# A change to a kernel

A Trainium2 kernel in Tile. Each change is traced through the code before it is run; then its result is given, and at the end why.

## The inputs

From the reference program:

~~~python
D_MODEL = 1024
BATCH = 1
SEQ = 512
DEPTH = 1
DEC_BATCH = 8
DEC_SEQ = 1
PAST_LEN = 4096
PAGE_SIZE = 128
MIX_WIDTH = D_MODEL
N_HEADS = 8
QK_NOPE = 64
QK_ROPE = 32
V_DIM = 64
MLA_WIDTH = N_HEADS * V_DIM
Q_RANK = D_MODEL // 4
KV_RANK = D_MODEL // 8
CHUNK = 128
N_CG = 8
CG_WIDTH = MIX_WIDTH - MLA_WIDTH
CG_DIM = CG_WIDTH // N_CG
D_FF = 2816
CONV_W = 3
PLE_DIM = 256
ROPE_THETA = 10000.0
EPS = 1e-6
Q_BLOCK = 128
SCALE = (QK_NOPE + QK_ROPE) ** -0.5
OFF_KV = Q_RANK
OFF_KR = Q_RANK + KV_RANK
OFF_U = OFF_KR + QK_ROPE
OFF_V = OFF_U + CG_WIDTH
IN_WIDTH = OFF_V + CG_WIDTH
kernel_name = 'hybrid_mla_chunkmlp_convffn_ple_step'
~~~

The reference program's inputs, by name, type and shape:

~~~text
x_prompt: float32 [1, 512, 1024]
x_sample: float32 [8, 1, 1024]
cache_ckv: float32 [1, 320, 128, 128]
cache_krope: float32 [1, 320, 128, 32]
state_conv: float32 [1, 8, 2, 5632]
page_table: int32 [8, 32]
p_prompt: float32 [1, 1, 512, 256]
p_sample: float32 [1, 8, 1, 256]
attn_norm_w: float32 [1, 1024]
w_in: float32 [1, 1024, 1440]
q_norm_w: float32 [1, 256]
w_uq: float32 [1, 256, 768]
q_nope_norm_w: float32 [1, 64]
q_rope_norm_w: float32 [1, 32]
kv_norm_w: float32 [1, 128]
k_rope_norm_w: float32 [1, 32]
w_uk: float32 [1, 128, 8, 64]
k_nope_norm_w: float32 [1, 64]
w_uv: float32 [1, 128, 8, 64]
w_s: float32 [1, 8, 128, 128]
b_s: float32 [1, 8, 128]
w_o: float32 [1, 1024, 1024]
ffn_norm_w: float32 [1, 1024]
w_ff_in: float32 [1, 1024, 5632]
conv_w: float32 [1, 3, 5632]
conv_b: float32 [1, 5632]
w_ff_out: float32 [1, 2816, 1024]
ple_norm_w: float32 [1, 1024]
w_ple_gate: float32 [1, 1024, 1024]
w_ple_proj: float32 [1, 256, 1024]
ple_post_norm_w: float32 [1, 1024]
~~~

## The kernel

This version passes the check below. Parts that the changes do not touch are left out, as marked.

~~~python
from contextlib import ExitStack
import concourse.bass as bass
import concourse.tile as tile
from concourse import mybir
from concourse._compat import with_exitstack
F32 = mybir.dt.float32
F32R = mybir.dt.float32r
BF16 = mybir.dt.bfloat16
I32 = mybir.dt.int32
U32 = mybir.dt.uint32
AF = mybir.ActivationFunctionType
ALU = mybir.AluOpType
AX = mybir.AxisListType
PSUM = bass.MemoryType.PSUM
D = 1024
T = 512
B = 8
NT = T + B
HT = NT // 2
DN = 64
DR = 32
DQ = DN + DR
R = 128
NPG = 32
NPOOL = 320
PAGE = 128
CGW = 512
NFF = 22
SCALE = float(DQ) ** -0.5
EPS = 1e-6
NCONST = 1389
NEG = -1.0e30
NU = 20
NW = 9
NWR = 3
NG = 10
NAT = 8
KRQ = 2
EF = 3
PF = 2
@with_exitstack
def trunk_step(ctx: ExitStack, tc: tile.TileContext, I, O):
    nc = tc.nc
    cp = ctx.enter_context(tc.tile_pool(name="cp", bufs=1))
    up = ctx.enter_context(tc.tile_pool(name="up", bufs=1))
    pmm = ctx.enter_context(tc.tile_pool(name="pmm", bufs=3, space=PSUM))
    pms = ctx.enter_context(tc.tile_pool(name="pms", bufs=2, space=PSUM))
    uid = [0]
    def nm(s):
        uid[0] += 1
        return f"{s}_{uid[0]}"
    def U(dt=F32):
        return up.tile([128, 1040], dt, tag="U", name=nm("u"), bufs=NU)
    def W(dt=F32):
        return up.tile([128, 1024], dt, tag="W", name=nm("w"), bufs=NW)
    def WR(dt=F32):
        return up.tile([128, 1024], dt, tag="WR", name=nm("wr"), bufs=NWR)
    def G(dt=F32):
        return up.tile([128, 520], dt, tag="G", name=nm("g"), bufs=NG)
    def A(dt=F32):
        return up.tile([128, 520], dt, tag="A", name=nm("a"), bufs=NAT)
    def Q(dt=F32):
        return up.tile([128, 512], dt, tag="sq", name=nm("sq"), bufs=3)
    def S(w=16, dt=F32):
        return up.tile([128, w], dt, tag=f"s{w}", name=nm("s"), bufs=10 if w == 16 else 1)
    def const(shape, dt, name):
        return cp.tile(shape, dt, tag=name, name=name)
    def mm():
        return pmm.tile([128, 2, 512], F32, tag="mm", name=nm("mm"))
    def ms():
        return pms.tile([128, 512], F32, tag="ms", name=nm("ms"))
    def u3(t, a, b):
        return t[:, 0:a * b].rearrange("p (a b) -> p a b", a=a)
    def pair(n, dt=F32):
        return [u3(U(dt), 2, NT) for _ in range(n)]
    g_at = const([128, 8], F32, "g_at")
    nc.sync.dma_start(g_at, I["g_at"])
    cst = const([128, NCONST], F32, "cst")
    off = [0]
    def take(n):
        off[0] += n
        return cst[:, off[0] - n:off[0]]
    g_ff, g_pl, g_po, g_q = take(8), take(8), take(8), take(2)
    g_kv, g_kr, g_qr = take(128), take(32), take(32)
    pid = take(1)
    g_qn, g_kn = take(1), take(1)
    rope_t = take(320).rearrange("p (t f) -> p t f", t=5)
    ident = take(128)
    trilT = take(128)
    maskf = take(128)
    cw = take(176).rearrange("p (m k) -> p m k", k=4)
    row8 = take(272)
    sel = take(8)
    sel_last = take(8)
    gqk8 = row8[:8, 0:128].rearrange("p (a d) -> p a d", a=2)
    ws8 = row8[:8, 128:144].rearrange("p (a d) -> p a d", a=2)
    eye8 = row8[:8, 144:272].rearrange("p (a d) -> p a d", a=2)
    ones = const([128, 128], F32, "ones")
    nc.vector.memset(ones, 1.0)
    inv_n = const([128, 3], F32, "inv_n")
    for i, n in enumerate((256, 128, 32)):
        nc.vector.memset(inv_n[:, i:i + 1], 1.0 / n)
    def sub(dl, src, dh, eng="v"):
        return (nc.vector if eng == "v" else nc.gpsimd).tensor_sub(dl, src, dh.bitcast(F32))
    def split(dh, dl, src, scale=None, h="a", l="v"):
        if h == "a":
            if scale is None:
                nc.scalar.copy(dh, src)
            else:
                nc.scalar.activation(dh, src, AF.Copy, scale=scale)
        else:
            nc.vector.tensor_copy(dh, src)
        if scale is None:
            sub(dl, src, dh, l)
        else:
            nc.vector.scalar_tensor_tensor(dl, src, scale, dh.bitcast(F32), op0=ALU.mult, op1=ALU.subtract)
    def mm3(out, lh, ll, rh, rl, start, stop):
        nc.tensor.matmul(out, lh, rh, start=start, stop=False)
        nc.tensor.matmul(out, lh, rl, start=False, stop=False)
        return nc.tensor.matmul(out, ll, rh, start=False, stop=stop)
    def mm_cols(out, lhsT, rhs):
        for q in range(0, 128, 32):
            r = nc.tensor.matmul(out[q:q + 32], lhsT[:, q:q + 32], rhs, start=True, stop=True, tile_position=(0, q))
        return r
    def newton(out, var, y0, t):
        nc.vector.scalar_tensor_tensor(t, var, -0.5, t, op0=ALU.mult, op1=ALU.mult)
        nc.vector.scalar_tensor_tensor(out, t, 1.5, y0, op0=ALU.add, op1=ALU.mult)
    def rsqrt_big(out, var, y0, t):
        nc.scalar.activation(y0, var, AF.Ln)
        nc.scalar.activation(y0, y0, AF.Exp, scale=-0.5)
        nc.scalar.activation(t, y0, AF.Square)
        newton(out, var, y0, t)
    def rsqrt_small(out, var, y, t):
        nc.vector.tensor_scalar(y.bitcast(I32), var.bitcast(I32), 1, None, op0=ALU.arith_shift_right)
        nc.vector.tensor_scalar(y.bitcast(I32), y.bitcast(I32), -1.0, float(0x5F3759DF), op0=ALU.mult, op1=ALU.add)
        for i in range(3):
            nc.vector.tensor_mul(t, y, y)
            newton(out if i == 2 else y, var, y, t)
    wunits = []
    wraw = []
    wsrc = {}
    wtiles = []
    def wq_add(src, w, l="v", scale=None, tile_=W, parts=1):
        cuts = [(i * w // parts, (i + 1) * w // parts) for i in range(parts)]
        wunits.append((src, l, scale or [None] * parts, tile_, cuts))
        return len(wunits) - 1
    def wload(i):
        while len(wraw) <= i:
            src, _, _, _, cuts = wunits[len(wraw)]
            wraw.append(WR())
            for a, b in cuts if len(wraw) == 1 else [(0, cuts[-1][1])]:
                nc.sync.dma_start(wraw[-1][:, a:b], src[:, a:b])
    def wget(i, ahead=3):
        while len(wtiles) < min(i + 1 + ahead, len(wunits)):
            n = len(wtiles)
            wload(n)
            _, l, scale, tile_, cuts = wunits[n]
            wh, wl = tile_(F32R), tile_(F32R)
            for (a, b), sc in zip(cuts, scale):
                split(wh[:, a:b], wl[:, a:b], wraw[n][:, a:b], scale=sc, l=l)
            wsrc[n], wraw[n] = wraw[n], None
            wtiles.append((wh, wl))
        return wtiles[i]
    k_qkr = [wq_add(I["w_qkr"][j], 832, tile_=U, parts=1 if j else 2) for j in range(4)]
    k_uq = [wq_add(I["w_uq"][j], 768, scale=[g_q[:, i:i + 1] for i in range(2)], parts=2) for j in range(2)]
    k_u = [wq_add(I["w_u"][m], 1024) for m in range(4)]
    k_v = [wq_add(I["w_v"][j], 1024) for j in range(4)]
    class Norm:
        def __init__(self):
            self.acc = None
        def add(self, src):
            q = G()
            nc.scalar.activation(q, src, AF.Square)
            if self.acc is None:
                self.acc = q
            else:
                nc.vector.tensor_add(self.acc, self.acc, q)
        def finish(self, out):
            var, y0, t = G(), G(), G()
            for b in range(2):
                bs = slice(b * HT, (b + 1) * HT)
                ps = ms()
                nc.tensor.matmul(ps[:, 0:HT], ones, self.acc[:, bs], start=True, stop=True)
                nc.vector.tensor_scalar(var[:, bs], ps[:, 0:HT], 1.0 / D, EPS, op0=ALU.mult, op1=ALU.add)
            rsqrt_big(out, var, y0, t)
    nc.scalar.preload_act_table_set("natural_log_exp_and_others")
    TOK = [(0, 128), (128, 128), (256, 128), (384, 128), (512, 8)]
    ORD = (4, 0, 1, 2, 3)
    ps = ms()
    for i in range(7):
        nc.tensor.matmul(ps[:, 0:128], ones, ones, start=True, stop=True)
    xh, xl = [], []
    zps = [mm() for _ in range(2)]
    n0 = Norm()
    wz = []
    rstd_b = const([128, NT], F32, "rstd_b")
    rtok = const([128, 5], F32, "rtok")
    nc.gpsimd.memset(rtok, 1.0)
    xs = up.tile([128, 256], F32, tag="ss", name="xs", bufs=2).rearrange("p (k t) -> p k t", k=8)
    ps4 = mm()
    def z_mm(t, j):
        if t == 4:
            for i in range(2):
                k = 2 * j + i
                q = 32 * (k % 4)
                nc.tensor.matmul(ps4[q:q + 32, 0, 0:416], xs[:, k], u3(wsrc[k_qkr[j]], 2, 416)[:, i], start=k < 4, stop=k >= 4,
                                 tile_position=(0, q))
            return
        t0, n = TOK[t]
        sl = slice(t0, t0 + n)
        wh, wl = wz[j]
        for i in range(2):
            mm3(zps[t // 2][:n, t % 2, 0:416], xh[j][:, i, sl], xl[j][:, i, sl], u3(wh, 2, 416)[:, i], u3(wl, 2, 416)[:, i],
                j == 0 and i == 0, j == 3 and i == 1)
    xr = []
    for j in range(4):
        xr.append([A(), A()])
        for i in range(2):
            nc.sync.dma_start(xr[j][i], I["xT"][j][:, i])
            if i == (j > 0):
                wload(k_qkr[j])
        if j == 1:
            nc.sync.dma_start(cst, I["cst"])
    for j in range(4):
        h_, v = pair(2, F32R)
        for i in range(2):
            g = g_at[:, 2 * j + i:2 * j + i + 1]
            nc.scalar.activation(h_[:, i], xr[j][i], AF.Copy, scale=g)
            nc.gpsimd.tensor_scalar(xs[:, 2 * j + i], xr[j][i][:, NT - 32:NT], g, None, op0=ALU.mult)
            nc.vector.scalar_tensor_tensor(v[:, i], xr[j][i], g, h_[:, i].bitcast(F32), op0=ALU.mult, op1=ALU.subtract)
        xh.append(h_)
        xl.append(v)
        wz.append(wget(k_qkr[j], 0))
        for i in range(2):
            n0.add(xr[j][i])
        xr[j] = None
        if j < 2:
            for t in ORD:
                z_mm(t, j)
    uT = [None] * 4
    def u_mm(m):
        wh, wl = wget(k_u[m], 1)
        wh, wl = u3(wh, 8, 128), u3(wl, 8, 128)
        ps = mm()
        for kt in range(8):
            j, i = kt // 2, kt % 2
            for b in range(2):
                bs = slice(b * HT, (b + 1) * HT)
                mm3(ps[:, b, 0:HT], wh[:, kt], wl[:, kt], xh[j][:, i, bs], xl[j][:, i, bs], kt == 0, kt == 7)
        uT[m] = A()
        nc.vector.tensor_mul(u3(uT[m], 2, HT), ps[:, :, 0:HT], u3(rstd_b, 2, HT))
        nc.scalar.activation(uT[m], uT[m], AF.Gelu_apprx_tanh)
    sqs = [S(), S()]
    for ssq in sqs:
        nc.gpsimd.memset(ssq, 1.0)
    zr, qlat = {}, {}
    def z_out(t):
        n = TOK[t][1]
        ssq = sqs[t in (2, 3)]
        zr[t] = G()
        if t == 4:
            nc.gpsimd.memset(zr[4][:, 0:416], 1.0)
        z = zps[t // 2][:n, t % 2, 0:416] if t < 4 else ps4[:8, 1, 0:416]
        if t == 4:
            part = Q()
            nc.scalar.copy(part[:, 0:416], ps4[:, 0, 0:416])
            nc.tensor.matmul(z, sel_last, part[:, 0:416], start=True, stop=True)
        nc.scalar.copy(zr[t][:n, 0:416], z)
        junk = Q()
        for i, (a, b) in enumerate(((0, 256), (256, 384), (384, 416))):
            k = t * 3 + i
            nc.scalar.activation(junk[:n, a:b], z[:, a:b], AF.Square, accum_out=ssq[:n, k:k + 1])
    for ts_ in ((4, 0, 1), (2, 3)):
        for t in ts_:
            for j in (2, 3):
                z_mm(t, j)
        if 4 in ts_:
            n0.finish(rstd_b)
        for t in ts_:
            z_out(t)
    ps = ms()
    for t, (t0, n) in enumerate(TOK):
        nc.tensor.matmul(ps[:n, 2 * t:2 * t + 2], rstd_b[0:1, t0:t0 + n], ones[0:1, 0:2], start=True, stop=True)
    nc.vector.tensor_copy(rtok[:, 0:4], ps[:, 0:8].rearrange("p (t a) -> p t a", a=2)[:, :, 0])
    nc.vector.tensor_copy(rtok[:8, 4:5], ps[:8, 8:9])
    rs3 = S()
    def t3(s):
        return s[:, 0:15].rearrange("p (t i) -> p t i", t=5)
    rtok3 = rtok.unsqueeze(2).to_broadcast([128, 5, 3])
    nc.vector.tensor_mul(t3(rs3), rtok3, inv_n.unsqueeze(1).to_broadcast([128, 5, 3]))
    nc.vector.tensor_mul(t3(rs3), t3(rs3), rtok3)
    wget(k_uq[1], 1)
    ctok = WR()[:, 0:640].rearrange("p (t f) -> p t f", t=5)
    cnew = const([8, 128], F32, "cnew")
    krt = const([128, 5, 32], F32, "krt")
    gq96 = const([96, 1], F32, "gq96")
    nc.vector.tensor_mul(gq96, g_qn[:96], g_kn[:96])
    nc.vector.tensor_scalar(gq96, gq96, SCALE, None, op0=ALU.mult)
    nc.vector.tensor_mul(gqk8[:, 0], gqk8[:, 0], gqk8[:, 1])
    ct = G()
    ct_h, ct_l = (up.tile([128, NT], F32R, tag="P2", name=nm("ct"), bufs=2) for _ in range(2))
    def rope_tables(dst, g):
        nc.vector.tensor_mul(dst[:, :, 0:32], rope_t[:, :, 0:32], g.unsqueeze(1).to_broadcast([128, 5, 32]))
        nc.vector.tensor_mul(dst[:, :, 32:48], rope_t[:, :, 32:48], g[:, 16:32].unsqueeze(1).to_broadcast([128, 5, 16]))
        nc.vector.tensor_mul(dst[:, :, 48:64], rope_t[:, :, 48:64], g[:, 0:16].unsqueeze(1).to_broadcast([128, 5, 16]))
    def rope(dst, src, cos, sn, a, b, eng=nc.vector):
        eng.tensor_mul(a, src, cos)
        eng.tensor_mul(b[:, :, 0:16], src[:, :, 16:32], sn[:, :, 0:16])
        eng.tensor_mul(b[:, :, 16:32], src[:, :, 0:16], sn[:, :, 16:32])
        eng.tensor_add(dst, a, b)
    rt = G()
    rt_k = rt[:, 0:320].rearrange("p (t f) -> p t f", t=5)
    rope_tables(rt_k, g_kr)
    kra = G()
    u_mm(0)
    for ts_, ssq in zip(((4, 0, 1), (2, 3)), sqs):
        y0, tt, comb = S(), S(), S()
        lo, hi = (0, 15) if 4 in ts_ else (6, 12)
        nc.vector.tensor_mul(ssq[:, lo:hi], ssq[:, lo:hi], rs3[:, lo:hi])
        nc.vector.tensor_scalar(ssq[:, lo:hi], ssq[:, lo:hi], EPS, None, op0=ALU.add)
        rsqrt_small(comb[:, lo:hi], ssq[:, lo:hi], y0[:, lo:hi], tt[:, lo:hi])
        nc.vector.tensor_mul(t3(comb)[:, lo // 3:hi // 3], t3(comb)[:, lo // 3:hi // 3],
                             rtok[:, lo // 3:hi // 3].unsqueeze(2).to_broadcast([128, (hi - lo) // 3, 3]))
        for t in ts_:
            t0, n = TOK[t]
            k = t * 3
            z = zr[t]
            nc.vector.tensor_scalar(z[:, 0:256], z[:, 0:256], comb[:, k:k + 1], None, op0=ALU.mult)
            nc.vector.scalar_tensor_tensor(ctok[:, t], z[:, 256:384], comb[:, k + 1:k + 2], g_kv, op0=ALU.mult, op1=ALU.mult)
            nc.vector.tensor_scalar(kra[:, t * 32:t * 32 + 32], z[:, 384:416], comb[:, k + 2:k + 3], None, op0=ALU.mult)
            pt_ = ms()
            for i in range(2):
                nc.tensor.transpose(pt_[:, i * 128:i * 128 + n], z[:n, i * 128:(i + 1) * 128], ident[:n, :n])
            nc.tensor.transpose(pt_[:, 256:256 + n], ctok[:n, t], ident[:n, :n])
            q = G(F32R)
            qv = q[:, 0:512].rearrange("p (a i n) -> p a i n", a=2, i=2)[:, :, :, 0:n]
            split(qv[:, 0], qv[:, 1], pt_[:, 0:256].rearrange("p (i n) -> p i n", i=2)[:, :, 0:n])
            nc.vector.tensor_copy(ct[:, t0:t0 + n], pt_[:, 256:256 + n])
            split(ct_h[:, t0:t0 + n], ct_l[:, t0:t0 + n], pt_[:, 256:256 + n])
            qlat[t] = q
    nc.gpsimd.tensor_copy(cnew, ctok[:8, 4])
    w5 = "p (t f) -> p t f"
    rope(krt, kra[:, 0:160].rearrange(w5, t=5), rt_k[:, :, 0:32], rt_k[:, :, 32:64],
         kra[:, 160:320].rearrange(w5, t=5), kra[:, 320:480].rearrange(w5, t=5))
    for nme, src in (("ckv", ctok), ("krope", krt)):
        nc.sync.dma_start(O[nme][0:T].rearrange("(t p) f -> p t f", p=128), src[:, 0:4])
        nc.sync.dma_start(O[nme][T:NT], src[:8, 4])
    wuk32 = G()
    nc.sync.dma_start(wuk32[:, 0:512], I["w_uk"])
    wukq = []
    for s in range(2):
        th, tl = (up.tile([128, 2, 260], F32R, tag="P", name=nm("wuk"), bufs=4) for _ in range(2))
        split(th[:, :, 0:256], tl[:, :, 0:256], u3(wuk32, 2, 256))
        wukq.append((th, tl))
    wuq = [wget(k_uq[j], 0) for j in range(2)]
    def h96(t, n=128):
        return t[:n, 0:768].rearrange("p (h d) -> p h d", d=DQ)
    rt = G()
    rt_q = rt[:, 0:320].rearrange("p (t f) -> p t f", t=5)
    rope_tables(rt_q, g_qr)
    qtok, ktok = {}, {}
    stg = G()
    stat, rsd, yt, yt2 = (stg[:, i * 120:i * 120 + 120].rearrange("p (t k) -> p t k", t=5) for i in range(4))
    nc.gpsimd.memset(stat, 1.0)
    for t in ORD:
        t0, n = TOK[t]
        qtok[t], ktok[t] = U(), U()
        q3, k3 = h96(qtok[t], n), h96(ktok[t], n)
        for hf in range(2):
            wh, wl = wuq[hf]
            pq = ms()
            for i in range(2):
                mm3(pq[:n, 0:384], qlat[t][:, i * 128:i * 128 + n], qlat[t][:, 256 + i * 128:256 + i * 128 + n],
                    u3(wh, 2, 384)[:, i], u3(wl, 2, 384)[:, i], i == 0, i == 1)
            hs = slice(hf * 4, hf * 4 + 4)
            nc.scalar.copy(q3[:, hs], pq[:n, 0:384].rearrange("p (h d) -> p h d", d=DQ))
            sq = Q()
            nc.scalar.activation(sq[:n, 0:384], pq[:n, 0:384], AF.Square)
            s3_ = sq[:n, 0:384].rearrange("p (h d) -> p h d", d=DQ)
            nc.vector.tensor_reduce(stat[:n, t, hf * 4:hf * 4 + 4], s3_[:, :, 0:DN], axis=AX.X, op=ALU.add)
            nc.vector.tensor_reduce(stat[:n, t, 16 + hf * 4:20 + hf * 4], s3_[:, :, DN:DQ], axis=AX.X, op=ALU.add)
        pk = ms()
        for a in range(2):
            mm3(pk[:n, a * 256:a * 256 + 256], ct_h[:, t0:t0 + n], ct_l[:, t0:t0 + n],
                wukq[0][0][:, a, 0:256], wukq[0][1][:, a, 0:256], True, True)
        nc.scalar.copy(k3[:, :, 0:DN], pk[:n].rearrange("p (h d) -> p h d", d=DN))
        sk = Q()
        nc.scalar.activation(sk[:n, 0:512], pk[:n], AF.Square)
        nc.vector.tensor_reduce(stat[:n, t, 8:16], sk[:n, 0:512].rearrange("p (h d) -> p h d", d=DN), axis=AX.X, op=ALU.add)
    u_mm(1)
    nc.vector.tensor_scalar(stat[:, :, 0:16], stat[:, :, 0:16], 1.0 / DN, EPS, op0=ALU.mult, op1=ALU.add)
    nc.vector.tensor_scalar(stat[:, :, 16:24], stat[:, :, 16:24], 1.0 / DR, EPS, op0=ALU.mult, op1=ALU.add)
    rsqrt_small(rsd, stat, yt, yt2)
    for t in ORD:
        n = TOK[t][1]
        eng = nc.gpsimd if t > 1 and t < 4 else nc.vector
        q3, k3 = h96(qtok[t], n), h96(ktok[t], n)
        eng.tensor_mul(k3[:, :, 0:DN], k3[:, :, 0:DN], rsd[:n, t, 8:16].unsqueeze(2).to_broadcast([n, 8, DN]))
        nc.scalar.copy(k3[:, :, DN:DQ], krt[:n, t:t + 1].to_broadcast([n, 8, DR]))
        eng.tensor_mul(q3[:, :, 0:DN], q3[:, :, 0:DN], rsd[:n, t, 0:8].unsqueeze(2).to_broadcast([n, 8, DN]))
        eng.tensor_mul(q3[:, :, DN:DQ], q3[:, :, DN:DQ], rsd[:n, t, 16:24].unsqueeze(2).to_broadcast([n, 8, DR]))
        ab = G()
        rope(q3[:, :, DN:DQ], q3[:, :, DN:DQ], rt_q[:n, t, 0:32].unsqueeze(1).to_broadcast([n, 8, DR]),
             rt_q[:n, t, 32:64].unsqueeze(1).to_broadcast([n, 8, DR]),
             ab[:n, 0:256].rearrange("p (h d) -> p h d", d=DR), ab[:n, 256:512].rearrange("p (h d) -> p h d", d=DR), eng)
    qs_, ks_ = qtok[4], ktok[4]
    qgT = const([96, 8, 8], F32, "qgT")
    ps = ms()
    for h in range(8):
        nc.tensor.transpose(ps[:96, h * 8:h * 8 + 8], qs_[:8, h * DQ:(h + 1) * DQ], ident[:8, :8])
    nc.vector.tensor_scalar(qgT.rearrange("p h b -> p (h b)"), ps[:96, 0:64], gq96[:, 0:1], None, op0=ALU.mult)
    nc.vector.tensor_mul(h96(ks_, 8)[:, :, 0:DN], h96(ks_, 8)[:, :, 0:DN], gqk8[:, 0:1].to_broadcast([8, 8, DN]))
    nc.vector.tensor_mul(qs_[:8, 0:768], qs_[:8, 0:768], ks_[:8, 0:768])
    snew = S()
    nc.vector.tensor_reduce(snew[:8, 0:8], h96(qs_, 8), axis=AX.X, op=ALU.add)
    nc.vector.tensor_scalar(snew[:8, 0:8], snew[:8, 0:8], SCALE, None, op0=ALU.mult)
    snall = const([128, 8, 8], F32, "snall")
    nc.gpsimd.memset(snall, NEG)
    nc.vector.tensor_mul(snall[:8], eye8[:, 0].rearrange("p (b h) -> p b h", b=8), snew[:8, 0:8].unsqueeze(1).to_broadcast([8, 8, 8]))
    nc.vector.tensor_add(snall[:8], snall[:8], eye8[:, 1].rearrange("p (b h) -> p b h", b=8))
    wukT = WR()
    nc.sync.dma_start(wukT[0:64, 0:1024], I["w_ukT"])
    ps = ms()
    for h in range(8):
        nc.tensor.matmul(ps[:, h * 8:h * 8 + 8], wukT[0:64, h * 128:(h + 1) * 128], qgT[0:64, h], start=True, stop=True)
    qtil = const([128, 8, 8], F32, "qtil")
    nc.vector.tensor_copy(qtil.rearrange("p h b -> p (h b)"), ps[:, 0:64])
    qbd = const([128, 8, 4, 8], F32, "qbd")
    nc.gpsimd.memset(qbd, 0.0)
    for j in range(4):
        nc.scalar.copy(qbd[32 * j:32 * j + 32, :, j, :], qgT[64:96].rearrange("p h b -> p b h"))
    bsb = G()
    for i in range(2):
        nc.sync.dma_start(bsb[64 * i:64 * i + 64, 0:512], I["bs2"][i:i + 1].to_broadcast([64, 512]))
    for m in (2, 3):
        u_mm(m)
    sgr = pair(2)
    vg = {}
    def v_out(t, ps):
        n = TOK[t][1]
        vg[t] = G()
        nc.scalar.activation(vg[t][:n, 0:512], ps, AF.Gelu_apprx_tanh, scale=rtok[:n, t:t + 1])
    def v_mm(t):
        t0, n = TOK[t]
        sl = slice(t0, t0 + n)
        ps = mm()[:n, 0]
        for j in range(4):
            wh, wl = wget(k_v[j], 3 - j)
            for i in range(2):
                mm3(ps, xh[j][:, i, sl], xl[j][:, i, sl], u3(wh, 2, 512)[:, i], u3(wl, 2, 512)[:, i],
                    j == 0 and i == 0, j == 3 and i == 1)
        v_out(t, ps)
    def mix(t):
        t0, n = TOK[t]
        v = vg[t]
        if t == 3:
            nc.sync.dma_start(O["vp"], v[:, 0:512])
        if t == 4:
            nc.sync.dma_start(O["vs"], v[:8, 0:512])
            mx = G()
            m3 = mx[:8, 0:512].rearrange("p (g d) -> p g d", g=8)
            nc.vector.tensor_mul(m3, v[:8, 0:512].rearrange("p (g d) -> p g d", g=8), ws8[:, 0].unsqueeze(2).to_broadcast([8, 8, 64]))
            nc.vector.tensor_add(m3, m3, ws8[:, 1].unsqueeze(2).to_broadcast([8, 8, 64]))
            ps = ms()
            for gp in range(4):
                nc.tensor.transpose(ps[:, gp * 8:gp * 8 + 8], mx[:8, gp * 128:(gp + 1) * 128], ident[:8, :8])
            for gp in range(4):
                nc.vector.tensor_mul(sgr[gp // 2][:, gp % 2, T:NT], ps[:, gp * 8:gp * 8 + 8], uT[gp][:, T:NT])
            return
        vh, vl = Q(F32R), Q(F32R)
        split(vh, vl, v[:, 0:512])
        ps = mm()
        for gp in range(4):
            o = ps[:, gp // 2, (gp % 2) * 256:(gp % 2) * 256 + 256]
            gs = slice(gp * 128, gp * 128 + 128)
            rs = slice(gp * 256, gp * 256 + 256)
            mm3(o, vh[:, gs], vl[:, gs], wsh[:, rs], wsl[:, rs], True, True)
        mt = G()
        mv = u3(mt, 4, 128)
        for i in range(2):
            pr = slice(64 * i, 64 * i + 64)
# ... lines 482 to 487 left out
    pts = const([1, 256], I32, "pts")
    nc.sync.dma_start(pts, I["pt"])
    ptq = const([128, 64], I32, "ptq")
    for j in range(4):
        nc.sync.dma_start(
            ptq[32 * j:32 * j + 32], I["pt4"][j:j + 1].to_broadcast([32, 64]))
    idx = const([128, 64], I32, "idx")
# ... lines 495 to 497 left out
    def s_load_group(b, g):
# ... lines 499 to 520 left out
        for j in range(4):
            page_dma.append(nc.sync.dma_start(pv[:, j], I["pages"][bass.ds(rs[j], 1)].rearrange("a p f -> (a p) f")))
    def page_tile(b, g):
        if b == 0 or (b > 1 and g in (1, 4, 7)):
            return W()
        return U()
    def s_load(b):
        for g in range(8):
            s_load_group(b, g)
# ... lines 530 to 538 left out
        def v_step():
            cs = slice(hp * 128, hp * 128 + 128)
            ps = ms()
            for t in range(4):
                ts_ = slice(t * 128, t * 128 + 128)
                nc.tensor.matmul(ps[:, ts_], ct[:, ts_], wuv[:, cs], start=True, stop=True)
            v = G()
            nc.scalar.copy(v[:, 0:512], ps)
            pq_[hp][0] = v
        def t_step(c, w):
            h = 2 * hp + c
            src, sc = ((qtok, gq96), (ktok, None))[w]
            ps = ms()
            for t in range(4):
                nc.tensor.transpose(ps[:96, t * 128:(t + 1) * 128], src[t][:, h * DQ:(h + 1) * DQ], ident)
            th, tl = (A(F32R), A(F32R)) if c else (G(F32R), G(F32R))
            split(th[:96, 0:512], tl[:96, 0:512], ps[:96], scale=None if sc is None else sc[:, 0:1])
            qk[2 * c + w] = (th, tl)
# ... lines 557 to 593 left out
    def pa_out(hp, qb):
        pt_, v = pst.pop((hp, qb)), pq_[hp][0]
        qs = slice(qb * 128, qb * 128 + 128)
        po = ms()
        for k in range(qb + 1):
            ks = slice(k * 128, k * 128 + 128)
            nc.tensor.matmul(po[:, 0:256], v[:, ks], pt_[:, k * 256:k * 256 + 256], start=(k == 0), stop=(k == qb))
        for c in range(2):
            pr = slice(64 * c, 64 * c + 64)
            nc.scalar.copy(atr[hp // 2][pr, hp % 2, qs], po[pr, c * 128:c * 128 + 128])
# ... lines 604 to 620 left out
    def s_page(q):
        n, j = q // 4, q % 4
        b, g = n // 8, n % 8
        if j == 0:
# ... lines 625 to 627 left out
            if g == 0:
                ss = up.tile([128, 256], F32, tag="ss", name=nm("ss"), bufs=2)
                raw = up.tile([128, 256], F32, tag="raw", name=nm("raw"), bufs=2)
                sc = up.tile([128, 288], F32, tag="sc", name=nm("sc"), bufs=2)
# ... lines 632 to 659 left out
    def s_softmax(b):
# ... lines 661 to 666 left out
        def act(*args, **kw):
            with tc.issue_after(squares[-1].ins):
                exps.append(nc.scalar.activation(*args, **kw))
        bst[b] = (scp, psum)
        hold = {}
        def after_keys(f):
            with tc.issue_after(kmms[-1].ins):
                f()
        def mx_t():
            hold["t"] = ms()
            after_keys(lambda: nc.tensor.transpose(hold["t"][:8, 0:128], m1[:, 0:8], ident))
        def mx_all():
            nc.vector.tensor_reduce(m2[:8, 0:1], hold["t"][:8, 0:128], axis=AX.X, op=ALU.max)
            nc.vector.tensor_scalar(m2[:8, 8:16], ident[:8, 0:8], m2[:8, 0:1], None, op0=ALU.mult)
        def mx_b():
            after_keys(lambda: nc.tensor.matmul(hold["t"][:, 128:136], ones[:8], m2[:8, 8:16], start=True, stop=True))
        return [
            lambda: nc.gpsimd.tensor_scalar(ss, ss, 1.0 / DN, EPS, op0=ALU.mult, op1=ALU.add),
# ... lines 685 to 699 left out
    def s_pv(b):
        scp, psum = bst.pop(b)
        pg = pages.pop(b)[1]
        po = ms()
        for c in range(32):
            q = 32 * (c % 4)
            nc.tensor.matmul(po[q:q + 32, 0:128], scp[:, c * 8:c * 8 + 32], pg[c // 4][:, c % 4, 128:256],
                             start=(c < 4), stop=(c >= 29), tile_position=(0, q))
        nc.tensor.matmul(po[0:32, 0:128], scp[:8, 256:288], cnew, start=False, stop=True, tile_position=(0, 0))
        bst[b] = (po, psum)
    def s_out(b):
        po, psum = bst.pop(b)
        ol = Q()[:, 0:128]
        with tc.issue_after(squares[-1].ins):
            nc.scalar.copy(ol, po[:, 0:128])
        bst[b] = (ol, psum)
    def s_fin(b):
        ol, psum = bst.pop(b)
        pt_ = ms()
        with tc.issue_after(kmms[-1].ins):
            mm_cols(pt_[:, 0:8], ol, sel)
        mm_cols(pt_[:, 8:16], ones, psum[:, 0:8])
        rc = S()
        nc.vector.reciprocal(rc[:, 0:8], pt_[:, 8:16])
        nc.vector.tensor_mul(olT[:, :, b], pt_[:, 0:8], rc[:, 0:8])
    cur, steps = [0], []
    def split_all(tiles, l):
        hs, ls = [], []
        for v in tiles:
            hs += pair(1, F32R)
            ls += pair(1, F32R)
            split(hs[-1], ls[-1], v, l=l)
        return hs, ls
    def s_pages(k):
        for _ in range(k):
            s_page(cur[0])
            cur[0] += 1
            if steps and cur[0] % 32 > 3:
                f = steps.pop(0)
                if f:
                    f()
    v_mm(4)
    wsr = W()
    nc.sync.dma_start(wsr[:, 0:1024], I["wsT"])
    nc.vector.tensor_mul(u3(wsr, 8, 128), u3(wsr, 8, 128), trilT.unsqueeze(1).to_broadcast([128, 8, 128]))
    wsh, wsl = WR(F32R), WR(F32R)
# ... lines 746 to 759 left out
    wuv = G()
    nc.sync.dma_start(wuv[:, 0:512], I["w_uv"])
    s_load(0)
    s_split(0)
# ... lines 764 to 788 left out
    THIRDS = [(0, 8), (8, 8), (16, 6)]
# ... lines 790 to 800 left out
    while cur[0] < 256:
# ... lines 802 to 813 left out
        if n == 63:
            wget(k_o[0], 3)
            x = pair(4)
            for j in range(4):
                nc.sync.dma_start(x[j], I["xT"][j])
    def halves(v):
        return v.rearrange("p (b t) -> p b t", b=2)
# ... lines 821 to 854 left out
    def wkt(k, nk):
        return [u3(w, nk, 128) for w in wget(k)]
    def proj_kt(ps, w, acts, kts, nk):
        for kt in kts:
            ah, al = acts(kt)
            for b in range(2):
                bs = slice(b * HT, (b + 1) * HT)
                mm3(ps[b][:, 0:HT], w[0][:, kt], w[1][:, kt], ah[:, bs], al[:, bs], kt == 0, kt == nk - 1)
    def proj(k, acts, nk):
        ps = mm()
        proj_kt((ps[:, 0], ps[:, 1]), wkt(k, nk), acts, range(nk), nk)
        return ps
    def proj_two(ks, acts, nk):
        ps, w = [], []
        for k in ks:
            w.append(wkt(k, nk))
            ps.append(mm())
            proj_kt((ps[-1][:, 0], ps[-1][:, 1]), w[-1], acts, range(nk - 1), nk)
        for p_, w_ in zip(ps, w):
            proj_kt((p_[:, 0], p_[:, 1]), w_, acts, [nk - 1], nk)
        return ps
    def proj_apart(k, acts, nk):
        w = wkt(k, nk)
        ps = [ms(), ms()]
        for b in range(2):
            bs = slice(b * HT, (b + 1) * HT)
            for kt in range(nk):
                ah, al = acts(kt)
                mm3(ps[b][:, 0:HT], w[0][:, kt], w[1][:, kt], ah[:, bs], al[:, bs], kt == 0, kt == nk - 1)
        return ps
    nf_ = Norm()
    hnh, hnl = [], []
    def ff_in(m, xv):
        if m % 2 == 0:
            hnh.extend(pair(1, F32R))
            hnl.extend(pair(1, F32R))
        split(hnh[m // 2][:, m % 2], hnl[m // 2][:, m % 2], xv, scale=g_ff[:, m:m + 1])
        nf_.add(xv)
    for i in range(4, 8):
        o_half(i, ath, atl, ff_in)
    hist = WR()
    nc.sync.dma_start(hist[:, 0:704], I["hist"])
    hb = up.tile([128, 44, 8], F32, tag="P2", name="hb", bufs=2)
    convb = up.tile([128, 44, 10], F32, tag="P2", name="convb", bufs=2)
    h4 = hist[:, 0:704].rearrange("p (m k b) -> p m k b", k=2, b=8)
    nc.sync.dma_start(O["convh"], h4[:, :, 1])
    nc.vector.tensor_mul(hb, h4[:, :, 0], cw[:, :, 0:1].to_broadcast([128, 44, 8]))
    hb2 = G()
    hb2v = hb2[:, 0:352].rearrange("p (m b) -> p m b", b=8)
    nc.vector.tensor_mul(hb2v, h4[:, :, 1], cw[:, :, 1:2].to_broadcast([128, 44, 8]))
    nc.vector.tensor_add(hb, hb, hb2v)
    nc.vector.tensor_add(hb, hb, cw[:, :, 3:4].to_broadcast([128, 44, 8]))
    NA = 4
    abuf = []
    for i in range(NA):
        t = up.tile([128, NT + 2], F32, tag="P", name=nm("abuf"), bufs=4)
        nc.gpsimd.memset(t[:, 0:2], 0.0)
        abuf.append(t)
    acnt = [0]
    def hn(kt):
        return hnh[kt // 2][:, kt % 2], hnl[kt // 2][:, kt % 2]
    def ff_half(m, ps):
        a = abuf[acnt[0] % NA]
        acnt[0] += 1
        nc.vector.tensor_mul(halves(a[:, 2:]), ps[:, :, 0:HT], halves(rstd_b))
        c = A()
        nc.scalar.activation(c[:, 0:T], a[:, 2:T + 2], AF.Identity, scale=cw[:, m, 2:3], bias=cw[:, m, 3:4])
        nc.vector.scalar_tensor_tensor(c[:, 0:T], a[:, 1:T + 1], cw[:, m, 1:2], c[:, 0:T], op0=ALU.mult, op1=ALU.add)
        nc.vector.scalar_tensor_tensor(c[:, 0:T], a[:, 0:T], cw[:, m, 0:1], c[:, 0:T], op0=ALU.mult, op1=ALU.add)
        nc.vector.scalar_tensor_tensor(c[:, T:NT], a[:, T + 2:NT + 2], cw[:, m, 2:3], hb[:, m], op0=ALU.mult, op1=ALU.add)
        nc.scalar.copy(convb[:, m], a[:, T:NT + 2])
        return c
    np_, ne = Norm(), Norm()
    e = []
    def e_mm(m):
        wh, wl = (w[:, 0:1024].rearrange("p (m k c) -> p m k c", m=4, k=2)[:, m % 4] for w in wget(k_pp[m // 4]))
        ps = mm()
        for kt in range(2):
            for b in range(2):
                bs = slice(b * HT, (b + 1) * HT)
                mm3(ps[:, b, 0:HT], wh[:, kt], wl[:, kt], peh[:, kt, bs], pel[:, kt, bs], kt == 0, kt == 1)
        e.append(up.tile([128, NT], F32, tag="P", name=nm("e"), bufs=4) if m < 4 else A())
        nc.scalar.copy(halves(e[m]), ps[:, :, 0:HT])
        ne.add(e[m])
    hph, hpl = [], []
    for th, (f0, nf) in enumerate(THIRDS):
        acth, actl = pair(nf // 2, F32R), pair(nf // 2, F32R)
        for f in range(nf):
            if th == 2 and f == 3:
                peh, pel = pair(2, F32R)
                for i in range(2):
                    pe = A()
                    nc.sync.dma_start(pe, I["peT"][:, i])
                    split(peh[:, i], pel[:, i], pe)
            ks = k_fi[f0 + f], k_fi[NFF + f0 + f]
            pg, pu = proj_two(ks, hn, 8) if f0 + f == 0 else (proj(k, hn, 8) for k in ks)
            if f0 + f == 0:
                nc.scalar.preload_act_table_set("natural_log_exp_and_others")
                nf_.finish(rstd_b)
            g = ff_half(f0 + f, pg)
            u_ = ff_half(NFF + f0 + f, pu)
            nc.scalar.activation(g, g, AF.Silu)
            nc.vector.tensor_mul(g, g, u_)
            split(acth[f // 2][:, f % 2], actl[f // 2][:, f % 2], g)
        if th == 2:
            for m in range(EF):
                e_mm(m)
        def act(kt):
            return acth[kt // 2][:, kt % 2], actl[kt // 2][:, kt % 2]
        first = proj_two([k_fo[th, m] for m in range(2)], act, nf)
        for m in range(8):
            ps = first[m] if m < 2 else proj(k_fo[th, m], act, nf)
            xv = x[m // 2][:, m % 2]
            nc.vector.tensor_add(halves(xv), halves(xv), ps[:, :, 0:HT])
            if th == 2:
                if m % 2 == 0:
                    hph += pair(1, F32R)
                    hpl += pair(1, F32R)
                split(hph[m // 2][:, m % 2], hpl[m // 2][:, m % 2], xv, scale=g_pl[:, m:m + 1])
                np_.add(xv)
                if m + EF < 8:
                    e_mm(m + EF)
    nc.sync.dma_start(O["conv"], convb)
    for m in range(8):
        ps = (proj if m < 7 else proj_apart)(k_pg[m], lambda kt: (hph[kt // 2][:, kt % 2], hpl[kt // 2][:, kt % 2]), 8)
        if m == 0:
            nc.scalar.preload_act_table_set("natural_log_exp_and_others")
            np_.finish(rstd_b)
            rse = G()
            ne.finish(rse)
        ev, xv = e[m], x[m // 2][:, m % 2]
        nc.vector.scalar_tensor_tensor(ev, ev, g_po[:, m:m + 1], rse, op0=ALU.mult, op1=ALU.mult)
        for b in range(2) if m == 7 else (slice(0, 2),):
            def part(v):
                return halves(v)[:, b]
            sg = A()
            nc.vector.tensor_mul(part(sg), ps[b][:, 0:HT] if m == 7 else ps[:, b, 0:HT], part(rstd_b))
            nc.scalar.activation(part(sg), part(sg), AF.Sigmoid)
            nc.vector.tensor_mul(part(sg), part(sg), part(ev))
            nc.vector.tensor_add(part(sg), part(sg), part(xv))
            nc.sync.dma_start(halves(O["yT"][m])[:, b], part(sg))
def _layout(inp):
    import numpy as np
    f = np.float32
    g = {k: np.asarray(v) for k, v in inp.items()}
    ac = np.ascontiguousarray
    def tiles(w):
        k, m = w.shape
        return ac(w.reshape(k // 128, 128, m // 128, 128).transpose(2, 1, 0, 3))
    def vec(v):
        return v.reshape(-1, 128).T
    a = {}
    xx = np.concatenate([g["x_prompt"][0], g["x_sample"][:, 0]], 0)
    a["xT"] = ac(xx.T.reshape(4, 2, 128, NT).transpose(0, 2, 1, 3))
    half = DR // 2
    inv = np.power(f(10000.0), -np.arange(half, dtype=f) * f(2.0 / DR)).astype(f)
    tab = np.zeros((128, 5, 64), f)
    for t in range(5):
        pos = (np.arange(128) + 128 * t if t < 4 else np.full(128, NPG * PAGE)).astype(f)
        ang = (pos[:, None] * inv[None]).astype(f)
        c, s = np.cos(ang).astype(f), np.sin(ang).astype(f)
        tab[:, t] = np.concatenate([c, c, -s, s], 1)
    def over(r, n=128):
        return np.broadcast_to(np.reshape(r, (1, -1)), (n, np.size(r)))
    def col(v):
        return np.concatenate([v, np.ones(128 - v.size, f)])[:, None]
    a["g_at"] = ac(vec(g["attn_norm_w"][0]))
    e8 = np.repeat(np.eye(8, dtype=f), 8, 1)
    row8 = np.zeros((128, 272), f)
    row8[:8] = np.concatenate([over(g["q_nope_norm_w"][0], 8), over(g["k_nope_norm_w"][0], 8), over(g["w_s"][0, :, 0, 0], 8),
                               over(g["b_s"][0, :, 0], 8), e8, np.where(e8 > 0, 0.0, NEG).astype(f)], 1)
    cw = np.stack([vec(g["conv_w"][0, 0]), vec(g["conv_w"][0, 1]), vec(g["conv_w"][0, 2]), vec(g["conv_b"][0])], 2)
    a["cst"] = np.concatenate(
        [vec(g["ffn_norm_w"][0]), vec(g["ple_norm_w"][0]), vec(g["ple_post_norm_w"][0]),
         vec(g["q_norm_w"][0]), over(g["kv_norm_w"][0]), over(g["k_rope_norm_w"][0]), over(g["q_rope_norm_w"][0]),
         (np.arange(128) % 32).astype(f)[:, None], col(g["q_nope_norm_w"][0]), col(g["k_nope_norm_w"][0]),
         tab.reshape(128, 320), np.eye(128, dtype=f), np.triu(np.ones((128, 128), f)),
         np.where(np.tril(np.ones((128, 128))) > 0, 0.0, NEG).astype(f), cw.reshape(128, 176), row8,
         np.tile(np.eye(32, 8, dtype=f), (4, 1)), np.tile(np.eye(32, 8, -24, dtype=f), (4, 1))], 1)
    a["pt"] = g["page_table"].reshape(1, 256)
    a["pt4"] = ac(g["page_table"].reshape(64, 4).T)
    a["hist"] = ac(g["state_conv"][0].transpose(2, 1, 0).reshape(44, 128, 2, 8).transpose(1, 0, 2, 3).reshape(128, 704))
    w = g["w_in"][0]
    a["w_qkr"] = ac(w[:, 0:416].reshape(4, 2, 128, 416).transpose(0, 2, 1, 3).reshape(4, 128, 832))
    a["w_u"] = tiles(w[:, 416:928]).reshape(4, 128, 1024)
    a["w_v"] = ac(w[:, 928:1440].reshape(4, 2, 128, 512).transpose(0, 2, 1, 3).reshape(4, 128, 1024))
    a["w_uq"] = ac(g["w_uq"][0].reshape(2, 128, 2, 384).transpose(2, 1, 0, 3).reshape(2, 128, 768))
    a["w_uk"] = ac(g["w_uk"][0].reshape(128, 512))
    a["w_ukT"] = ac(g["w_uk"][0].transpose(2, 1, 0).reshape(64, 1024))
    a["w_uv"] = ac(g["w_uv"][0].reshape(128, 512))
    a["wsT"] = ac(g["w_s"][0].transpose(2, 0, 1).reshape(128, 1024))
    a["bs2"] = ac(g["b_s"][0].reshape(4, 2, 128).transpose(1, 0, 2).reshape(2, 512))
    c = g["cache_ckv"][0]
    a["pages"] = ac(np.concatenate([c.transpose(0, 2, 1), c], 2))
    a["krT"] = ac(g["cache_krope"][0].transpose(0, 2, 1).reshape(NPOOL * DR, PAGE))
    wo = g["w_o"][0]
    a["w_o"] = ac(np.concatenate(
        [tiles(h).reshape(4, 2, 128, 512).transpose(0, 2, 1, 3).reshape(4, 128, 1024) for h in (wo[512:], wo[:512])]))
    a["w_ffi"] = tiles(g["w_ff_in"][0]).reshape(44, 128, 1024)
    wo = g["w_ff_out"][0]
    for i, (f0, nf) in enumerate([(0, 8), (8, 8), (16, 6)]):
        a[f"w_ffo{i}"] = tiles(wo[f0 * 128:(f0 + nf) * 128]).reshape(8, 128, nf * 128)
    pe = np.concatenate([g["p_prompt"][0, 0], g["p_sample"][0, :, 0]], 0)
    a["peT"] = ac(pe.T.reshape(2, 128, NT).transpose(1, 0, 2))
    a["w_pp"] = ac(tiles(g["w_ple_proj"][0]).reshape(2, 4, 128, 256).transpose(0, 2, 1, 3).reshape(2, 128, 1024))
    a["w_pg"] = tiles(g["w_ple_gate"][0]).reshape(8, 128, 1024)
    return a
_OUTS = {"yT": (8, 128, NT), "ckv": (NT, R), "krope": (NT, DR), "vp": (128, CGW), "vs": (8, CGW),
         "conv": (128, 44, 10), "convh": (128, 44, 8)}
def kernel(**inputs):
    import numpy as np
    import concourse.bacc as _bacc
    from concourse.bass_utils import run_bass_kernel_spmd as _run
    arrays = _layout(inputs)
    nc = _bacc.Bacc("TRN2", target_bir_lowering=False, num_devices=1)
    I = {k: nc.dram_tensor(k, v.shape, mybir.dt.from_np(v.dtype), kind="ExternalInput").ap() for k, v in arrays.items()}
    O = {k: nc.dram_tensor("out_" + k, s, F32, kind="ExternalOutput").ap() for k, s in _OUTS.items()}
    I["w_ffo"] = [I["w_ffo0"], I["w_ffo1"], I["w_ffo2"]]
    with tile.TileContext(nc) as tc:
        trunk_step(tc, I, O)
    res = _run(nc, [arrays], core_ids=[0]).results[0]
    r = {k: np.asarray(res["out_" + k]) for k in _OUTS}
    y = r["yT"].reshape(D, NT).T
    conv = r["conv"].transpose(2, 1, 0).reshape(10, 2 * NFF * 128)
    convh = r["convh"].transpose(2, 1, 0).reshape(8, 2 * NFF * 128)
    ac = np.ascontiguousarray
    return (
        ac(y[None, :T]), ac(y[T:, None]),
        ac(r["ckv"][None, None, :T]), ac(r["krope"][None, None, :T]),
        ac(r["ckv"][None, T:, None]), ac(r["krope"][None, T:, None]),
        ac(r["vp"][None, None]), ac(r["vs"][None, :, None]),
        ac(conv[None, None, 0:2]), ac(np.stack([convh, conv[2:10]], 1)[None]),
    )
~~~

## The check

Each version is built for the chip and then run in the instruction-level simulator with its race detector on. The run must end, and the outputs must be finite and agree with the reference within bounds. A version can fail by a data race, a semaphore race, a deadlock, NaN or inf, wrong values, a read of memory that it has not written, or a refusal by the build. The simulator fills memory that was never written with NaN and refuses most reads of bytes that still belong to an earlier tile. Tile gives a tile its slot at its first write; tiles of one tag take their slots in the order in which the code first writes them, while other ready work may be reordered; a deadlock over slots is found when the kernel is built.

## Change 1, to the kernel above

~~~diff
--- before.py
+++ after.py
@@ -29,6 +29,7 @@
 SCALE = float(DQ) ** -0.5
 EPS = 1e-6
 NCONST = 1389
+NEARLY = 685
 NEG = -1.0e30
 NU = 20
 NW = 9
@@ -86,12 +87,13 @@
     g_qn, g_kn = take(1), take(1)
     rope_t = take(320).rearrange("p (t f) -> p t f", t=5)
     ident = take(128)
+    sel = take(8)
+    sel_last = take(8)
+    assert off[0] == NEARLY
     trilT = take(128)
     maskf = take(128)
     cw = take(176).rearrange("p (m k) -> p m k", k=4)
     row8 = take(272)
-    sel = take(8)
-    sel_last = take(8)
     gqk8 = row8[:8, 0:128].rearrange("p (a d) -> p a d", a=2)
     ws8 = row8[:8, 128:144].rearrange("p (a d) -> p a d", a=2)
     eye8 = row8[:8, 144:272].rearrange("p (a d) -> p a d", a=2)
@@ -219,8 +221,7 @@
             nc.sync.dma_start(xr[j][i], I["xT"][j][:, i])
             if i == (j > 0):
                 wload(k_qkr[j])
-        if j == 1:
-            nc.sync.dma_start(cst, I["cst"])
+    nc.sync.dma_start(cst[:, 0:NEARLY], I["cst"][:, 0:NEARLY])
     for j in range(4):
         h_, v = pair(2, F32R)
         for i in range(2):
@@ -290,6 +291,7 @@
     nc.vector.tensor_mul(t3(rs3), rtok3, inv_n.unsqueeze(1).to_broadcast([128, 5, 3]))
     nc.vector.tensor_mul(t3(rs3), t3(rs3), rtok3)
     wget(k_uq[1], 1)
+    nc.sync.dma_start(cst[:, NEARLY:], I["cst"][:, NEARLY:])
     ctok = WR()[:, 0:640].rearrange("p (t f) -> p t f", t=5)
     cnew = const([8, 128], F32, "cnew")
     krt = const([128, 5, 32], F32, "krt")
@@ -1028,9 +1030,9 @@
         [vec(g["ffn_norm_w"][0]), vec(g["ple_norm_w"][0]), vec(g["ple_post_norm_w"][0]),
          vec(g["q_norm_w"][0]), over(g["kv_norm_w"][0]), over(g["k_rope_norm_w"][0]), over(g["q_rope_norm_w"][0]),
          (np.arange(128) % 32).astype(f)[:, None], col(g["q_nope_norm_w"][0]), col(g["k_nope_norm_w"][0]),
-         tab.reshape(128, 320), np.eye(128, dtype=f), np.triu(np.ones((128, 128), f)),
-         np.where(np.tril(np.ones((128, 128))) > 0, 0.0, NEG).astype(f), cw.reshape(128, 176), row8,
-         np.tile(np.eye(32, 8, dtype=f), (4, 1)), np.tile(np.eye(32, 8, -24, dtype=f), (4, 1))], 1)
+         tab.reshape(128, 320), np.eye(128, dtype=f),
+         np.tile(np.eye(32, 8, dtype=f), (4, 1)), np.tile(np.eye(32, 8, -24, dtype=f), (4, 1)), np.triu(np.ones((128, 128), f)),
+         np.where(np.tril(np.ones((128, 128))) > 0, 0.0, NEG).astype(f), cw.reshape(128, 176), row8], 1)
     a["pt"] = g["page_table"].reshape(1, 256)
     a["pt4"] = ac(g["page_table"].reshape(64, 4).T)
     a["hist"] = ac(g["state_conv"][0].transpose(2, 1, 0).reshape(44, 128, 2, 8).transpose(1, 0, 2, 3).reshape(128, 704))
~~~

### Trace

1. Hunks in order.
 - `NEARLY = 685` is a new module constant.
 - `sel` and `sel_last` move from the tail of the `take` sequence to just after `ident`, with an assert on `off[0]`.
 - The single `nc.sync.dma_start(cst, I["cst"])` at `j == 1` becomes a DMA of columns 0:685 after the whole input-load loop.
 - A second DMA of columns 685: follows `wget(k_uq[1], 1)`.
 - `_layout` moves the two `np.tile` blocks behind `np.eye(128)`.
 - The buffer touched is `cst` [128,1389], one slot, same size.

2. Does the assert hold? 8+8+8+2 = 26; `g_kv` 154; `g_kr` 186; `g_qr` 218; `pid` 219; `g_qn`, `g_kn` 221; `rope_t` 541; `ident` 669; `sel` 677; `sel_last` 685. It holds. Then `trilT` 813, `maskf` 941, `cw` 1117, `row8` 1389 = `NCONST`.

3. Does the host array match? Its concatenation is 26 columns of vectors, 128+32+32, 1, 1, 1, 320, eye 128, tile 8, tile 8, triu 128, mask 128, cw 176, row8 272. Each `take` meets its block: `sel` gets `np.eye(32, 8)` and `sel_last` gets `np.eye(32, 8, -24)`, in that order. Width is 1389 on both sides, so no view is shifted.

4. Are both DMAs legal? The first moves [128,685] fp32, 2740 bytes per partition. The second moves 704 columns, 2816 bytes, starting at byte 2740, a multiple of 4, which is what the Trainium skill's SBUF page asks of an fp32 operand. Source rows have pitch 1389 elements with a contiguous last dimension. Destination ranges [0,685) and [685,1389) are disjoint and together cover the tile, so completion order between them is immaterial.

5. Which early columns are read first, and is the writer ahead in the program? Loop 2 scales by `g_at`, a separate tile. `wget(k_qkr[j], 0)` has `scale=None`, and j=0..3 never expands unit 4. The first reader is in `z_out(4)`: `nc.tensor.matmul(z, sel_last, part[:, 0:416], ...)`, columns 677:685. Next comes `wget(k_uq[1], 1)`, scaling by `g_q` in columns 24:26. Both follow the first DMA and fall inside 0:685. This is why `sel_last` had to move; at its old place it would have been unwritten there.

6. Is any late column read before the second DMA? Between the two DMAs stand the z work, `n0.finish`, `rtok`, `rs3` and the `wget`. None names `trilT`, `maskf`, `cw`, `gqk8`, `ws8` or `eye8`. The first late access is `nc.vector.tensor_mul(gqk8[:, 0], gqk8[:, 0], gqk8[:, 1])`, a few lines below the second DMA. It also writes those bytes; had the DMA been placed after it, the product would be overwritten. As written, the order is DMA, then read-modify-write, and Tile emits the dependency wait. `trilT`, `eye8`, `ws8` and `cw` readers come later still.

7. The left-out lines (mix, o_half, pa_score, pa_t, prep_items, s_load_group, s_page, s_softmax, s_split and neighbours) all stand after the second DMA in the text, and the helper bodies are called there, so use of `maskf` or `pid` inside them has its writer earlier.

8. Can the new place on the sync queue close a cycle? The `WR` tag has three slots. `wload(k_qkr[3])` waits for unit 0's slot, and the early `cst` DMA now stands behind it in the code. Unit 0 is released after its split and after `z_mm(4, 0)`. These need `xr[0]`, `g_at`, `xs` and the PSUM tile `ps4`; with `zps` that makes exactly three `mm` slots, all fresh. The `ms` tile of the warm-up matmuls needs only `ones`. Nothing there needs `cst`. The eight `xr` tiles fit the eight `A` slots. The queue therefore advances.

9. Same question for the second DMA. `wget(k_uq[1], 1)` expands to 7 units, loading units 4, 5 and 6. Unit 6 waits for unit 3's raw slot, read by its split and `z_mm(4, 3)`; units 4 and 5 wait for units 1 and 2. The splits of 4 and 5 need `g_q`, which is in the early DMA already ahead on the queue. No step before the second DMA consumes a late column. Even if dependencies covered the whole tile, it would wait only on earlier accesses: the first `cst` DMA and readers such as `sel_last` and `g_q`. The queue is free of a loop.

10. Is the later `ident` reader covered? The transposes in the comb loop use columns 541:669, early part, and `rope_tables` reads 221:541. Both have one writer.

11. Weighing: space is unchanged, layout agrees on both sides, and no read precedes its writer. The riskiest access is the in-place product on `gqk8`, closed by the `cst[:, NEARLY:]` DMA standing above it; `sel_last` is closed by its move to 677:685. The expectation is that the version passes.

Verdict before the run: it passes the check (chance of passing: 96 in 100).

### Result

The version passed the check. It also gave the right result on a Trainium2 chip.

## Why change 1 passed

A near version read memory that it had not written, or went out of bounds:

~~~text
RuntimeError: Attempt to read data for sbuf tensor cst_69 (id: 7) accessed memory that's uninitialized
~~~

From that version to this one:

~~~diff
--- before.py
+++ after.py
@@ -292,4 +292,5 @@
     nc.vector.tensor_mul(t3(rs3), t3(rs3), rtok3)
     wget(k_uq[1], 1)
+    nc.sync.dma_start(cst[:, NEARLY:], I["cst"][:, NEARLY:])
     ctok = WR()[:, 0:640].rearrange("p (t f) -> p t f", t=5)
     cnew = const([8, 128], F32, "cnew")
@@ -310,5 +311,4 @@
         eng.tensor_mul(b[:, :, 16:32], src[:, :, 0:16], sn[:, :, 16:32])
         eng.tensor_add(dst, a, b)
-    nc.sync.dma_start(cst[:, NEARLY:], I["cst"][:, NEARLY:])
     rt = G()
     rt_k = rt[:, 0:320].rearrange("p (t f) -> p t f", t=5)
~~~

The easiest place to break is the first access to a column at or beyond 685. In program order that is `nc.vector.tensor_mul(gqk8[:, 0], gqk8[:, 0], gqk8[:, 1])`, which reads and rewrites part of `row8`, columns 1117:1389 of `cst`. The passing version has `nc.sync.dma_start(cst[:, NEARLY:], I["cst"][:, NEARLY:])` directly after `wget(k_uq[1], 1)`, a few lines above that product, so Tile sees the write first and makes the product wait for it.

The near version issued the same DMA after the `rope` helper, below the product. Its run stopped with "Attempt to read data for sbuf tensor cst_69 (id: 7) accessed memory that's uninitialized". The message names the tensor, not the reader; the `gqk8` product is likely the one, since it is the only access to late columns between the two places. Tile orders accesses as the code writes them, so a DMA written later cannot supply an earlier read.

The other risk, early columns, is closed by moving `sel_last` to 677:685, inside the first DMA, before `z_out(4)` reads it. The host array moves the same blocks, and `assert off[0] == NEARLY` fixes the split. The deciding rule comes from the code order and the message.

The trace in hindsight. Step 6 decided it: it names the `gqk8` product as the first late access and puts the DMA above it. It adds that a later DMA would overwrite the product; the near run shows the uninitialized read is met first. Step 8 recounts correctly: `zps` and `ps4` take exactly three `mm` slots, `wload(k_qkr[3])` waits for unit 0's slot with the early `cst` DMA behind it in the code, and unit 0 is released after its split and after `z_mm(4, 0)`. Step 7 rests on left-out lines only by their position in the text. The result settles the queue doubts of steps 8 and 9.

To carry over. When one constant load is split in two and the second part is issued later, list every view of the late columns and check that the DMA stands above the first access, including small in-place preparation such as the `gqk8` product.
